# A change to a kernel

A Trainium2 kernel in raw Bass. Each change is traced through the code before it is run; then its result is given, and at the end why.

## The inputs

From the reference program:

~~~python
D_MODEL = 1024
BATCH = 1
SEQ = 512
DEPTH = 1
HEAD_DIM = 64
N_HEADS_A = 4
N_HEADS_C = 4
N_HEADS_D = 4
CONV_CH = 4 * HEAD_DIM
CONV_K = 3
MIX_WIDTH = (N_HEADS_A + N_HEADS_C + N_HEADS_D) * HEAD_DIM + CONV_CH
N_GROUPS = MIX_WIDTH // HEAD_DIM
BLOCK = 128
CMP_LEN = 32
CMP_STRIDE = 16
CMP_HIDDEN = 256
SEL_BLOCK = 64
N_SELECT = 16
NSA_WINDOW = 512
N_NSA_BRANCH = 3
DILATED_CONFIGS = ((128, 1), (512, 4), (2048, 16))
D_FF = -(-(8 * D_MODEL) // (3 * 256)) * 256
A_COLS = N_HEADS_A * HEAD_DIM + 6 * HEAD_DIM + N_NSA_BRANCH * N_HEADS_A
IN_COLS = A_COLS + 3 * CONV_CH + 3 * N_HEADS_C * HEAD_DIM + 3 * N_HEADS_D * HEAD_DIM
NEG_INF = -1e30
FORCE_SCORE = 1e6
RMS_EPS = 1e-6
D_SSM = 512
SSM_GROUP = 16
N_SSM_GROUPS = D_SSM // SSM_GROUP
SSM_STATE = 64
D_ATTN = D_MODEL - D_SSM
N_Q_HEADS = D_ATTN // HEAD_DIM
N_KV_HEADS = 2
Q_PER_KV = N_Q_HEADS // N_KV_HEADS
KV_DIM = N_KV_HEADS * HEAD_DIM
D_IN = D_SSM + D_ATTN + 2 * KV_DIM
WINDOW = 128
N_BUCKETS = 32
def setup_inputs(seed=0):
    out = dict(first_inputs(seed))
    for name, value in second_inputs(seed + 1).items():
        if name != "x":
            out[name + "_2"] = value
    return out
def setup_inputs(seed=0):
    import zlib
    import numpy as np
    out = dict(_drawn_inputs(seed))
    spreads = {}
    factors = {'b_gate': 2.833,
     'g_q_nsa': 8.0,
     'g_k_cmp': 8.0,
     'g_k_slc': 8.0,
     'g_k_win': 8.0,
     'pe_k_cmp': 6.826,
     'g_q_dil': 8.0,
     'g_k_dil': 7.6,
     'g_out': 3.765,
     'g_ffn': 5.037,
     'b_mod_2': 2.922,
     'norm1_w_2': 6.017,
     'lam_re_2': 64.0,
     'lam_im_2': 46.488,
     'log_dt_2': 55.248,
     'ssm_b_re_2': 64.0,
     'ssm_b_im_2': 64.0,
     'ssm_c_re_2': 64.0,
     'ssm_c_im_2': 59.232,
     'b_glu_2': 64.0,
     'q_norm_w_2': 8.0,
     'k_norm_w_2': 8.0,
     'sinks_2': 188.538,
     'out_norm_ssm_2': 63.76,
     'out_norm_attn_2': 63.328,
     'norm2_w_2': 16.169,
     'conv_b_2': 30.72,
     'rel_bias_2': 8.0}
    for name, (base, spread) in spreads.items():
        noise = np.random.default_rng([zlib.crc32(name.encode()), seed]).standard_normal(out[name].shape)
        drawn = base * np.exp(spread * noise) if base else spread * noise
        out[name] = jnp.asarray(drawn.astype(out[name].dtype))
    for name, factor in factors.items():
        out[name] = (out[name] * factor).astype(out[name].dtype)
    return out
~~~

## The kernel

This version passes the check below. Parts that the changes do not touch are left out, as marked.

~~~python
from contextlib import ExitStack
import numpy as np
import concourse.bass as bass
from concourse import mybir
F = mybir.dt.float32
R = mybir.dt.float32r
ACT = mybir.ActivationFunctionType
ALU = mybir.AluOpType
AX = mybir.AxisListType
P = 128
S = 512
D = 1024
KT = D // P
NT = S // P
HD = 64
CW = 2048
# ... lines 17 to 22 left out
TS = 4
NCK = S // TS
# ... lines 25 to 55 left out
class Chain:
    def __init__(self, eng, sem, start=0):
        self.eng, self.sem, self.n = eng, sem, start
    def link(self, ins):
        self.n += 1
        ins.then_inc(self.sem, 1)
        self.eng.wait_ge(self.sem, self.n)
    def mark(self, ins):
        self.n += 1
        ins.then_inc(self.sem, 1)
        return self.n
    def need(self, n):
        self.eng.wait_ge(self.sem, n)
# ... lines 69 to 106 left out
class Norm:
    def __init__(self, k, name, acc, root, bank):
        self.acc, self.root, self.bank = acc, root, bank
# ... lines 110 to 116 left out
    def add(self, eng, k, j):
        eng.wait_ge(self.squared, j + 1)
        if j == 1:
            ins = eng.tensor_tensor(self.acc[:, :], k.sq[:, 0, :], k.sq[:, 1, :], ALU.add)
        else:
            eng.wait_ge(self.added, j - 1)
            ins = eng.tensor_tensor(self.acc[:, :], self.acc[:, :], k.sq[:, j % 4, :], ALU.add)
# ... lines 124 to 138 left out
    act.activation(hi, src, ACT.Copy, scale=gain).then_inc(norm.rounded, 1)
# ... lines 140 to 143 left out
def shifted_dve(dve, k, scaled, rounded, split, x, gain, shift, xhi, xlo):
    def scale(j):
# ... lines 146 to 160 left out
class FeedForward:
# ... lines 162 to 199 left out
        k, n, bank = self.k, self.down_chunk(half, j), self.k.bank[4 + j % 2]
# ... lines 201 to 241 left out
    def act_up_conv(self, act, i, taps, bias):
# ... lines 243 to 245 left out
        for a, s in ((1, gate), (0, val)):
            act.activation(k.sq[:, s, :], k.bank[s][:, :], ACT.Identity, bias=bias[:, 2 * i + a:2 * i + a + 1],
                           scale=taps[:, 6 * i + 3 * a + 2:6 * i + 3 * a + 3]).then_inc(self.conved, 1)
# ... lines 249 to 272 left out
    def dve_down(self, dve, x, half, j, gain=None):
        k = self.k
        dve.wait_ge(k.w_used, self.down_chunk(half, j) + 1)
        if gain is None:
            ins = dve.tensor_tensor(x[:, j, :], x[:, j, :], k.bank[4 + j % 2][:, :], ALU.add)
        else:
            ins = dve.scalar_tensor_tensor(out=x[:, j, :], in0=k.bank[4 + j % 2][:, :], scalar=gain[:, j:j + 1],
                                           in1=x[:, j, :], op0=ALU.mult, op1=ALU.add)
        ins.then_inc(self.added, 1)
class Modulation:
# ... lines 283 to 311 left out
    def multiply(self, dve, steps):
        for e in range(self.at, min(self.at + steps, 8 * self.N)):
# ... lines 314 to 324 left out
            else:
                dve.wait_ge(self.step, e)
                ins = dve.scalar_tensor_tensor(out=acc, in0=w, scalar=self.c[:, j:j + 1], in1=acc,
# ... lines 328 to 352 left out
def attention(k, name, units, branches, sbank, tbank, obank, place):
    n = len(units)
    scored, biased, exped, normed, turned, moved, summed, stored = (
# ... lines 356 to 406 left out
    def dve_step(dve, chain, g):
        def bias(u):
# ... lines 409 to 428 left out
    def act_step(act, g):
        def exps(u):
            unit = units[u]
            act.wait_ge(biased, u + 1)
            act.activation(k.prob[:, u % 4, 0:unit.width], k.prob[:, u % 4, 0:unit.width], ACT.Exp,
                           bias=k.nmax[:, u:u + 1], scale=-1.0, accum_out=k.rsum[:, u:u + 1]).then_inc(exped, 1)
# ... lines 435 to 459 left out
def program(nc, io):
    root_ctx = ExitStack()
    with root_ctx:
# ... lines 463 to 468 left out
        k.sem = stage_sem
        def sb(name, shape, dt=F, ctx=root_ctx):
            return ctx.enter_context(nc.sbuf_tensor(name, shape, dt))
        k.bank = [root_ctx.enter_context(nc.psum_tensor(f"bank{i}", [P, 512], F)) for i in range(8)]
# ... lines 473 to 510 left out
        own = Own(dve_own)
# ... lines 512 to 519 left out
        def here():
            return (nc.sbuf_base + 31) // 32 * 32
        def over(name, shape, offset, dt=F):
            return nc.alloc_sbuf_tensor_at(name, shape, dt, offset=offset)
        TILE = 4 * S
        o_at = here()
# ... lines 526 to 553 left out
        k.sq = over("x_squares", [P, 4, S], prob_at)
# ... lines 555 to 631 left out
        with nc.Block() as block:
            @block.sync
            def _(sp):
                sp.dma_start(param[:, 0:KT], io["param"][:, 0:KT]).then_inc(gain_in, 16)
                for n in range(4):
                    part = slice(CW // 4 * n, CW // 4 * (n + 1))
# ... lines 638 to 662 left out
            def _(act):
# ... lines 664 to 675 left out
                def values_out(to, n, i0, i1):
                    w = in_width(n) // KT
                    for i in range(i0, i1):
                        last = act.activation(to[:, i, :], in_bank(n, i // 2)[:, 256 * (i % 2):256 * (i % 2) + w], ACT.Copy,
                                              scale=r_col[:, i:i + 1])
                    last.then_inc(stored_t, 1)
                for n in range(4):
                    part = slice(CW // 4 * n, CW // 4 * (n + 1))
# ... lines 684 to 705 left out
                act.activation(root16[:, :], k.bank[4][:, :], ACT.Ln, bias=eps_col[:, 0:1],
                               scale=1.0 / HD).then_inc(h_root, 1)
# ... lines 708 to 725 left out
                act.activation(sq_cmp[:, 1, 0:NCMP], k.bank[7][:, 0:NCMP], ACT.Ln, bias=eps_col[:, 0:1],
                               scale=1.0 / P).then_inc(c_root, 1)
# ... lines 728 to 753 left out
            def _(dve):
# ... lines 755 to 762 left out
                def features_out(n, t):
                    dve.wait_ge(*((tile_made, halves_made(n)) if t == 0 else (k.w_used, n + 1)))
                    tile = 2 * IN[n][1] + t
                    if tile in (T_QC, T_QC + 1):
                        ins = dve.scalar_tensor_tensor(out=proj[:, tile, :], in0=in_bank(n, t)[:, :], scalar=0.125,
                                                       in1=k.root[:, :], op0=ALU.mult, op1=ALU.mult)
                    else:
                        ins = dve.tensor_tensor(proj[:, tile, :], in_bank(n, t)[:, :], k.root[:, :], ALU.mult)
                    ins.then_inc(stored_f, 1)
                def table(h, d):
                    dve.scalar_tensor_tensor(out=tables[:, h, :], in0=c("dist"), scalar=2.0 ** -(2 * h + 1 + d),
                                             in1=c("dilated" if d else "causal"), op0=ALU.mult,
                                             op1=ALU.subtract).then_inc(tab_made, 1)
# ... lines 776 to 782 left out
                def cmp_bias():
                    dve.wait_ge(s_c, 1)
                    dve.wait_ge(ctab_made, 4)
                    for h in range(4):
                        a = NT * NCMP * (h // 2)
                        mark = chain.mark(dve.tensor_tensor(
# ... lines 789 to 792 left out
                    dve.tensor_tensor(pc16, pc16, cstat[:, 0, :].unsqueeze(2).broadcast_to([P, 16, NCMP]),
                                      ALU.subtract).then_inc(b_c, 1)
# ... lines 795 to 821 left out
                for kv in range(2):
                    rows = slice(HD * kv, HD * kv + HD)
                    toks = proj[rows, T_CV, :].rearrange("p (n l) -> p l n", l=16)
                    for par in range(2):
                        for half in range(2):
                            ins = dve.tensor_tensor(
# ... lines 828 to 866 left out
                for h in range(4):
                    dve.scalar_tensor_tensor(out=ctab[:, h, :], in0=c("cdist"), scalar=2.0 ** -(2 * h + 1),
                                             in1=c("cmask"), op0=ALU.mult, op1=ALU.subtract).then_inc(ctab_made, 1)
# ... lines 870 to 873 left out
                def convolve(t, part):
                    y = o_all[:, 2 + t, :]
                    chain.need(marks[-1])
                    if part == 0:
                        ins = dve.tensor_tensor(gated, proj[:, T_CC + t, :], proj[:, T_CU + t, :], ALU.mult)
                    elif part == 1:
                        ins = dve.tensor_scalar(y, gated, taps[:, t, 2:3], None, ALU.mult)
                    elif part < 4:
                        back = part - 1
                        ins = dve.scalar_tensor_tensor(out=y[:, back:S], in0=gated[:, 0:S - back],
                                                       scalar=taps[:, t, 2 - back:3 - back], in1=y[:, back:S],
                                                       op0=ALU.mult, op1=ALU.add)
                    else:
                        ins = dve.tensor_tensor(y, y, proj[:, T_CB + t, :], ALU.mult)
# ... lines 888 to 1077 left out
        st_even, st_odd, st_ln, st_keep, st_rest, st_exp, st_out, st_stored, st_later, st_masked, st_cap = (
            k.sem(f"stick_{w}") for w in ("scored_even", "scored_odd", "logged", "kept", "summed", "exped", "multiplied",
# ... lines 1080 to 1093 left out
        k.sq = sb("squares", [P, 4, S], ctx=mid_ctx)
# ... lines 1095 to 1097 left out
        powers = sb("b_powers", [P, TS, 2, 4, P], ctx=ssm_ctx)
        cols = sb("ssm_cols", [P, 21, 16], ctx=ssm_ctx)
        round_cols = sb("round_cols", [P, 2], ctx=ssm_ctx)
        twist_at = (nc.sbuf_base + 31) // 32 * 32
        twist = sb("ssm_products", [P, 2, S], ctx=ssm_ctx)
# ... lines 1103 to 1110 stand in the diff
        r2, r3 = Norm(k, "r2", square_sum, k.root, k.bank[6]), Norm(k, "r3", square_sum, k.root, k.bank[6])
        ffn = FeedForward(k, "ffn", GU, io["w_gu"], io["w_down"], xhi, xlo, hhi, hlo, following=2)
        gn_sq, gn_took, gn_log, gn_inv, gn_wide, gn_scaled, gn_hi, gn_lo, added1 = (
            k.sem(f"group_{w}") for w in ("squared", "taken", "logged", "inverted", "spread", "scaled",
# ... lines 1115 to 1121 left out
            return (k.bank[0], k.bank[1]) if t % 2 == 0 else (k.bank[6], k.bank[7])
        shift1, scale1, gate1, shift2, scale2, gate2 = (mods[:, 8 * n:8 * n + 8] for n in range(6))
# ... lines 1124 to 1129 stand in the diff
         FIMN) = range(21)
        with nc.Block() as block:
            @block.sync
            def _(sp):
                sp.dma_start(x[:, :, :], io["x"]).then_inc(x_in, 16)
                sp.wait_ge(st_out, 2)
                modulation.load(sp, 0)
# ... lines 1137 to 1142 stand in the diff
                        if modulation.turn_of(4 * (half - 1)) == n - GU - 4:
                            modulation.load(sp, half)
            @block.gpsimd
            def _(pool):
                chain = pool_chain(pool)
                def ts(out, a, s1, s2, op0, op1=None):
                    chain.link(pool.tensor_scalar(out, a, s1, s2, op0, op1) if op1 is not None
                               else pool.tensor_scalar(out, a, s1, s2, op0))
                def tt(out, a, b, op):
                    chain.link(pool.tensor_tensor(out, a, b, op))
                lam_im = pr("lam_im")
                pool.memset(round_cols[:, 0:1], ROUND)
                pool.memset(round_cols[:, 1:2], -ROUND)
                ts(col(LR), pr("lam_re"), -1e-4, None, ALU.min)
                pool.wait_ge(col_exp, 1)
                pool.tensor_tensor(col(XM), col(DT), col(LR), ALU.mult).then_inc(col_den, 1)
# ... lines 1159 to 1165 left out
                pool.tensor_scalar(col(RED), col(RED), 3.1415925, -3.1415925, ALU.min, ALU.max).then_inc(col_den, 1)
                pool.wait_ge(col_den, 2)
# ... lines 1168 to 1173 left out
                pool.tensor_tensor(col(DEN), col(DEN), col(T1), ALU.add).then_inc(col_den, 1)
# ... lines 1175 to 1197 left out
                pool.wait_ge(a_moved, 2)
# ... lines 1199 to 1209 left out
            def _(act):
                chain = act_chain(act)
                def logs(h):
# ... lines 1213 to 1220 left out
                    for u in range(UNITS):
                        chain.need(marks[u])
                        act.activation(t[u], t[u], ACT.Ln, bias=1.0).then_inc(st_ln, 1)
# ... lines 1224 to 1233 left out
                def log_mean(rows, bank, taken):
                    act.wait_ge(gn_took, taken)
                    act.activation(group_inv[rows, :], bank[rows, :], ACT.Ln, bias=eps_col[rows, 0:1],
                                   scale=1.0 / HD).then_inc(gn_log, 1)
                def inverse_root(rows, logged):
                    act.wait_ge(gn_log, logged)
                    act.activation(group_inv[rows, :], group_inv[rows, :], ACT.Exp, scale=-0.5).then_inc(gn_inv, 1)
# ... lines 1241 to 1260 left out
                for t in range(4):
# ... lines 1262 to 1268 left out
                    if t == 1:
                        act.wait_ge(col_den, 2)
                        act.activation(col(MAG), col(XM), ACT.Exp).then_inc(col_sin, 1)
                        act.preload_act_table_set("silu_and_others")
                        act.activation(col(SIN), col(RED), ACT.Sin).then_inc(col_sin, 1)
                        act.activation(col(HALFSIN), col(RED), ACT.Sin, scale=0.5).then_inc(col_sin, 1)
                        modulation.start(act)
# ... lines 1276 to 1281 stand in the diff
                        if half == 0 and i in (6, 8):
                            act.wait_ge(a_turned, i // 2 - 2)
# ... lines 1284 to 1297 stand in the diff
                chain = dve_chain(dve)
                def kept_logs(h):
                    for u in range(UNITS):
# ... lines 1301 to 1304 left out
                        chain.link(dve.scalar_tensor_tensor(out=t, in0=stick_bank(h, u)[:, unit_cols(u)], scalar=0.0,
# ... lines 1306 to 1336 left out
                def scale(e, j):
# ... lines 1338 to 1340 left out
                def split(e, j):
# ... lines 1342 to 1345 left out
                    dve.tensor_tensor(glo[:, j, :], o_all[:, j, :], ghi[:, j, :].bitcast(F),
                                      ALU.subtract).then_inc(gn_lo, 1)
# ... lines 1348 to 1378 left out
                own.dve = chain.n
# ... lines 1380 to 1387 left out
                        plain_rest(dve, r2, j, xlo[:, j, :], x[:, j, :], g_ffn[:, j:j + 1], xhi[:, j, :])
# ... lines 1389 to 1394 stand in the diff
                    for j in range(KT):
                        ffn.dve_down(dve, x, half, j)
# ... lines 1397 to 1408 stand in the diff
                def stick_scores(*heads):
# ... lines 1410 to 1507 left out
                for half in range(2):
                    for i in range(HALF * half, HALF * half + HALF):
# ... lines 1510 to 1512 left out
                        if half == 0 and i in (5, 7):
                            a = i // 2 - 2
                            pe.wait_ge(a_made, a + 1)
                            if a == 1:
                                pe.wait_ge(a_moved, 1)
# ... lines 1518 to 1522 left out
                    for j in range(KT):
# ... lines 1524 to 1529 stand in the diff
        gone(ffn_ctx)
        nc.clear_and_free_semaphores(block_sems)
        nc.all_engine_barrier()
# ... lines 1533 to 1543 stand in the diff
        kx2 = sb("kx2", [P, S], ctx=mix_ctx)
        k.nmax = sb("nmax2", [P, 32], ctx=mix_ctx)
        k.rsum = sb("rsum2", [P, 32], ctx=mix_ctx)
        xhi = over("xhi_in2", [P, KT, S], o_at, R)
# ... lines 1548 to 1554 stand in the diff
        prob2 = over("prob2", [P, 6, 260], xlo_at)
        probT2 = over("probT2", [P, 2, 256 * NT], xlo_at + 6240)
        square_b = over("square_b", [P, S], xlo_at + 4160)
        lag = over("lag_weights", [P, 4, TS, P], twist_at)
        states = [over("states0", [P, 2, 8, NCK], raw_at + 4 * TILE),
                  powers[:, 0:2, :, :, :].rearrange("p n a t c -> p n (a t) c")]
# ... lines 1561 to 1572 stand in the diff
                               "heads2_scaled", "heads2_done"))
        (sm_zhi, sm_zlo, sm_sig, sm_done, v_made, v_turned, v_summed, v_scanned, s_parts, s_made, lag_sum, lag_zero,
         lag_set, y_made, y_sum) = (k.sem(f"ssm_{w}") for w in (
             "z_rounded", "z_split", "sigmoid", "done", "inputs", "turned_in", "summed", "scanned", "parts", "states",
             "lag_sums", "lag_zeros", "lag_weights", "y", "y_sum"))
# ... lines 1578 to 1585 stand in the diff
        turn_bank = (k.bank[2], k.bank[7])
        o_bank = k.bank[3]
# ... lines 1588 to 1603 left out
        def steps_of(rows, b):
            return proj2[rows, b, :].rearrange("p (c t) -> p c t", t=TS)
        with nc.Block() as block:
# ... lines 1607 to 1613 stand in the diff
                    sp.wait_ge(k.w_lo, n - 1 if raw_of(n) == raw_of(n - 2) and raw_of(n - 1) != raw_of(n) else n)
                    sp.dma_start(k.raw[:, raw_of(n), :], src).then_inc(k.w_loaded[n % 2], 16)
                load(IN2 + 4, io["w_in2"][IN2_AT[4]])
                sp.wait_ge(rel_sb, 1)
# ... lines 1618 to 1625 stand in the diff
                load(GLU, io["w_glu"])
                load(OUT2, io["w_out2"][0])
# ... lines 1628 to 1634 stand in the diff
                chain = pool_chain(pool)
                def tt(out, a, b, op):
                    chain.link(pool.tensor_tensor(out, a, b, op))
# ... lines 1638 to 1644 stand in the diff
                    tt(both[1], ssm_c[:, 1, :, :], wide(ops[1]), ALU.mult)
                    tt(lift[:, a, :, 0, :], both[0], both[1], ALU.subtract)
                pool.sem_inc(c_taken, 1)
                for d in range(TS):
                    for a, other, op in ((0, 1, ALU.add), (1, 0, ALU.subtract)):
                        tt(both[0], lift[:, a, :, d, :], wide(ARE), ALU.mult)
                        tt(both[1], lift[:, other, :, d, :], wide(AIM), ALU.mult)
                        pool.tensor_tensor(lift[:, a, :, d + 1, :], both[0], both[1], op).then_inc(lifted, 1)
                        pool.wait_ge(lifted, 2 * d + a + 1)
                pool.wait_ge(lag_sum, 1)
                pool.memset(lag[:, :, :, :], 0.0).then_inc(lag_zero, 1)
                own.pool = chain.n
            @block.scalar
            def _(act):
# ... lines 1659 to 1662 left out
                    act.activation(k.whi[:, n % 2, :], k.raw[:, raw_of(n), :], ACT.Copy).then_inc(k.w_hi, 1)
                def first_tile(n, tile, bank):
# ... lines 1665 to 1687 stand in the diff
                def exps(p):
                    act.wait_ge(l_maxed, p + 1)
                    for r in range(2):
                        i, h, at, _ = local(p, r)
                        s, u = 2 * (p % 3) + r, 2 * p + r
                        act.activation(prob2[:, s, at:257], prob2[:, s, at:257], ACT.Exp, bias=k.nmax[:, u:u + 1],
# ... lines 1694 to 1703 left out
                def store(g):
# ... lines 1705 to 1731 stand in the diff
                next_weights(IN2 + 4)
                first_tile(IN2 + 3, 4, k.bank[0])
                act.wait_ge(evac2a, 4)
                square(1)
                act.wait_ge(evac2v, 4)
                square(2)
                act.wait_ge(h2_sum, 3)
                act.activation(root_a[0:96, :], k.bank[7][0:96, :], ACT.Ln, bias=eps_col[0:96, 0:1],
                               scale=1.0 / HD).then_inc(h2_root, 1)
                act.wait_ge(h2_root, 1)
                act.activation(root_a[0:96, :], root_a[0:96, :], ACT.Exp, scale=-0.5).then_inc(h2_inv, 1)
                next_weights(GLU)
                first_tile(IN2 + 4, 6, k.bank[0])
                act.wait_ge(evac2a, 5)
                square(3)
                act.wait_ge(evac2v, 5)
                square(4)
                act.wait_ge(h2_sum, 5)
                act.activation(root_b[0:64, :], k.bank[7][0:64, :], ACT.Ln, bias=eps_col[0:64, 0:1],
                               scale=1.0 / HD).then_inc(h2_root, 1)
                act.wait_ge(h2_root, 2)
                act.activation(root_b[0:64, :], root_b[0:64, :], ACT.Exp, scale=-0.5).then_inc(h2_inv, 1)
# ... lines 1754 to 1773 left out
                own.act = chain.n
            @block.vector
            def _(dve):
                chain = dve_chain(dve)
                def next_rest(n):
                    dve.wait_ge(k.w_hi, n + 1)
                    dve.tensor_tensor(k.wlo[:, n % 2, :], k.raw[:, raw_of(n), :], k.whi[:, n % 2, :].bitcast(F),
                                      ALU.subtract).then_inc(k.w_lo, 1)
# ... lines 1782 to 1807 stand in the diff
                        bank = in_banks[q][:, :].rearrange("p (b a c) -> p b a c", b=2, a=2)
                        here4, tiles = slice(q, q + 5, 4), slice(8 * pair + q, 8 * pair + q + 5, 4)
                        cos, sin = circle[:, tiles, 0, :], circle[:, tiles, 1, :]
# ... lines 1811 to 1815 left out
                    for a, op in ((0, ALU.add), (1, ALU.subtract)):
# ... lines 1817 to 1825 left out
                def spin_back(n, part):
# ... lines 1827 to 1838 left out
                    elif part == 4:
                        dve.wait_ge(s_parts, 4 * n + 4)
                        dve.tensor_tensor(st[:, 0, four, :], back_tmp[:, 0], back_tmp[:, 1], ALU.subtract).then_inc(s_made, 1)
# ... lines 1842 to 1851 left out
                def bias(p):
# ... lines 1853 to 1873 left out
                shifted_dve(dve, k, h3_scaled, h3_rounded, h3_split, x, lambda j: scale1[:, j:j + 1],
                            lambda j: shift1[:, j:j + 1], xhi, xlo)
                chain.link(modulation.finish(dve))
# ... lines 1877 to 1897 stand in the diff
                dve.wait_ge(k.w_used, IN2 + 3)
                dve.tensor_copy(v2[:, :, :], k.bank[7][:, :].rearrange("p (i n) -> p i n", n=P)).then_inc(evac2v, 1)
# ... lines 1900 to 1907 left out
                dve.wait_ge(rel_out, 16)
# ... lines 1909 to 1911 left out
                dve.wait_ge(rel_in, 16)
                chain.link(dve.tensor_copy(bias2[:, :, 256], pr("sinks")))
                second_tile(IN2 + 4, 7)
                dve.wait_ge(evac2a, 5)
                dve.wait_ge(evac2v, 5)
# ... lines 1917 to 1937 left out
            def _(pe):
# ... lines 1939 to 1946 left out
                def inputs(pair):
                    for b in (2 * pair, 2 * pair + 1):
                        for a in range(2):
                            for t in range(TS):
                                for q in range(4):
                                    r = slice(32 * q, 32 * q + 32)
                                    at = NCK * (2 * (b % 2) + a)
                                    mm = pe.matmul(in_banks[q][:, at:at + NCK], powers[r, TS - 1 - t, a, b, :],
                                                   steps_of(r, b)[:, :, t], start=(t == 0), stop=(t == TS - 1))
                    mm.then_inc(v_made, 1)
                def sums2(m, n):
                    pe.wait_ge(h2_sq, m + 1)
                    sq = head_squares2(m)
                    row = m if m < 3 else m - 3
                    group_sums(pe, k.bank[7], row, n, sq[:, :] if m in (0, 3, 4) else sq).then_inc(h2_sum, 1)
                def wide2(m):
                    pe.wait_ge(h2_inv, 1 if m < 3 else 2)
                    if m >= 2:
                        pe.wait_ge(h2_scaled, m)
# ... lines 1966 to 1972 stand in the diff
                        at = 32 * TS * (i // 4)
                        for a in range(2):
                            mm = pe.matmul(y_bank[r, at:at + 32 * TS], bt[:, a, 32 * i:32 * i + 32],
                                           lift[:, a, i, 0:TS, :].rearrange("p d n -> p (d n)"), start=(a == 0),
                                           stop=(a == 1))
                    mm.then_inc(lag_sum, 1)
                def lags(b):
# ... lines 1980 to 1982 left out
                    out = y_bank[:, :].rearrange("p (c t) -> p c t", t=TS)
# ... lines 1984 to 1987 left out
                def from_states(b):
                    pe.wait_ge(s_made, 2 * b + 2)
                    pe.wait_ge(lifted, 8)
# ... lines 1991 to 2031 left out
                pe_tiles(pe, k, IN2 % 2, [k.bank[t][:, :] for t in range(2)], xhi, xlo, h3_split).then_inc(k.w_used, 1)
                pe.wait_ge(hot_in, 32)
                pe.matmul(k.bank[3][0:8, 0:384], rel[:, :], hot[:, :], start=True, stop=True).then_inc(rel_made, 1)
                for a in range(2):
                    for t in range(4):
                        mm = pe.transpose(k.bank[4 + a][:, P * t:P * t + P], powers[:, 0, a, t, :], k.ident)
                    mm.then_inc(bt_made, 1)
                pe.wait_ge(k.w_lo, IN2 + 2)
                pe.wait_ge(evac2a, 1)
                features(IN2 + 1, 0).then_inc(half_made, 1)
                pe.wait_ge(evac2v, 1)
                features(IN2 + 1, 1).then_inc(k.w_used, 1)
                pe.wait_ge(rel_sb, 1)
                pe.wait_ge(bt_sb, 2)
# ... lines 2046 to 2048 left out
                pe.wait_ge(evac2a, 2)
                features(n, 0).then_inc(half_made, 1)
                pe.wait_ge(evac2v, 2)
# ... lines 2052 to 2062 left out
                pe.wait_ge(evac2a, 3)
                features(IN2 + 3, 0).then_inc(half_made, 1)
                features(IN2 + 3, 1).then_inc(k.w_used, 1)
                pe.wait_ge(k.w_lo, IN2 + 5)
                pe.wait_ge(evac2a, 4)
                features(IN2 + 4, 0, range(4))
                pe.wait_ge(evac2v, 4)
                for m in range(3):
                    sums2(m, 3)
                features(IN2 + 4, 0, range(4, KT)).then_inc(half_made, 1)
# ... lines 2073 to 2117 left out
        part = sb("out2_part", [P, 4, S], ctx=tail_ctx)
# ... lines 2119 to 2123 left out
        h6_scaled, h6_rounded, h6_split = k.sem("norm2_scaled"), k.sem("norm2_rounded"), k.sem("norm2_split")
        out_a, part_a, part_b, added_a, added_b, stored = (
            k.sem(f"out2_{w}") for w in ("attn", "attn_scaled", "ssm_scaled", "attn_added", "added",
# ... lines 2127 to 2130 left out
        with nc.Block() as block:
            @block.sync
            def _(sp):
                for n in range(OUT2 + 3, ffn2.last):
                    load_chunk(sp, k, n % 2, io["w_out2"][n - OUT2] if n < UP2 else ffn2.source(n), after_lo=n - 1)
                for j in range(KT):
                    sp.wait_ge(ffn2.added, KT + j + 1)
                    sp.dma_start(io["out"][:, j, :], x[:, j, :]).then_inc(stored, 16)
                sp.wait_ge(stored, 16 * KT)
            @block.gpsimd
            def _(pool):
                def add_attn(j):
                    pool.wait_ge(part_a, j + 1)
                    pool.tensor_tensor(x[:, j, :], x[:, j, :], part[:, j % 2, :], ALU.add).then_inc(added_a, 1)
# ... lines 2145 to 2158 left out
            def _(act):
# ... lines 2160 to 2173 left out
                for t in range(4):
                    act.activation(part[:, t, :], k.bank[t][:, :], ACT.Sigmoid,
                                   bias=pr("b_glu")[:, t:t + 1]).then_inc(sm_sig, 1)
# ... lines 2177 to 2204 left out
            def _(dve):
# ... lines 2206 to 2214 left out
                def from_ssm(c):
# ... lines 2216 to 2222 left out
                    for j in (2 * c, 2 * c + 1):
                        dve.wait_ge(part_b, j + 1)
                        dve.wait_ge(added_a, j + 1)
                        dve.tensor_tensor(x[:, j, :], x[:, j, :], part[:, 2 + j % 2, :], ALU.add).then_inc(added_b, 1)
                for t in range(4):
                    dve.wait_ge(sm_zhi, t + 1)
                    dve.tensor_tensor(zlo[:, t, :], y[:, t, :], zhi[:, t, :].bitcast(F),
                                      ALU.subtract).then_inc(sm_zlo, 1)
# ... lines 2231 to 2233 left out
                for t in range(4):
                    dve.wait_ge(sm_sig, t + 1)
                    dve.tensor_tensor(y[:, t, :], y[:, t, :], part[:, t, :], ALU.mult).then_inc(sm_done, 1)
# ... lines 2237 to 2317 left out
        for half in range(2):
# ... lines 2319 to 2341 left out
    return kept, const, np.tile(np.arange(S, dtype=np.float32), (P, 1)), spread.reshape(16, 8 * P).astype(np.float32), hot
def col(v):
    return v.reshape(-1, P).T
# ... lines 2345 to 2347 left out
def lay_out(a):
# ... lines 2349 to 2398 left out
    kept, const, time, spread, hot = constants()
# ... lines 2400 to 2419 left out
def kernel(**inputs):
# ... lines 2421 to 2424 left out
    io = {name: nc.dram_tensor(f"in_{name}", v.shape, F, kind="ExternalInput").ap() for name, v in arrays.items()}
    io["out"] = nc.dram_tensor("out_x", (P, KT, S), F, kind="ExternalOutput").ap()
    io["rel_scratch"] = nc.dram_tensor("rel_scratch", (8, P, 384), F, kind="Internal").ap()
# ... lines 2428 to 2430 left out
~~~

## The check

Each version is built for the chip and then run in the instruction-level simulator with its race detector on. The run must end, and the outputs must be finite and agree with the reference within bounds. A version can fail by a data race, a semaphore race, a deadlock, NaN or inf, wrong values, a read of memory that it has not written, or a refusal by the build. The simulator fills memory that was never written with NaN and refuses most reads of bytes that still belong to an earlier tile.

## Change 1, to the kernel above

~~~diff
--- before.py
+++ after.py
@@ -1103,8 +1103,10 @@
         ffn_ctx = ExitStack()
         a_rows = sb("a_rows", [P, 2, S], ctx=ffn_ctx)
         xhi = nc.alloc_sbuf_tensor_at("xhi_ffn1", [P, KT, S], R, offset=o_at)
+        circle_at = here()
         xlo = sb("xlo_ffn1", [P, KT, S], R, ffn_ctx)
         modulation = Modulation(k, io, sb, ffn_ctx, pr, mods, keep_sem)
+        time_at = here()
         hhi = over("hhi_half", [P, HALF, S], STICK_END, R)
         hlo = over("hlo_half", [P, HALF, S], STICK_END + HALF * TILE, R)
         ghi, glo = hhi[:, 0:KT, :], hlo[:, 0:KT, :]
@@ -1124,6 +1126,14 @@
         g_ffn = pr("g_ffn")
         b_in, col_exp, col_sin, col_den, col_inv, a_made, a_turned, a_moved = (
             k.sem(f"ssm_{w}") for w in ("b_in", "exponents", "sines", "denominator", "inverse", "wide", "turned", "rows"))
+        time_in, time_set, turned, angled, sined, half_sined, circled = (
+            k.sem(f"circle_{w}") for w in ("time_in", "time_set", "turns", "angles", "sines", "half_sines", "cosines"))
+        time = over("time", [P, S], time_at)
+        angles = over("angles", [P, 4, S], o_at)
+        half_sines = over("half_sines", [P, 2, S], o_at + 4 * TILE)
+        circle = over("cos_sin", [P, 16, 2, NCK], circle_at)
+        chunk_time = time[:, :].rearrange("p (c t) -> p c t", t=TS)[:, :, 0]
+        clock = k.bank[6][:, 0:NCK]
         def col(n):
             return cols[:, n, :]
         (LR, DT, XM, MAG, TURN, KK, RED, SIN, HALFSIN, COS, ARE, AIM, DEN, FRE, FIM, T1, TH_HI, TH_LO, LESS, MAGC,
@@ -1137,6 +1147,7 @@
                 modulation.load(sp, 1)
                 sp.dma_start(powers[:, 0, :, :, :], io["ssm_b"].rearrange("p (a t n) -> p a t n", a=2, t=4))\
                     .then_inc(b_in, 16)
+                sp.dma_start(time[:, :], io["time"]).then_inc(time_in, 16)
                 for n in range(GU, IN2 + 4):
                     load_chunk(sp, k, n % 2, ffn.source(n) if n < IN2 else io["w_in2"][IN2_AT[n - IN2]], after_lo=n - 1)
                     for half in range(2, 2 * modulation.N):
@@ -1276,6 +1287,23 @@
                         act.preload_act_table_set("natural_log_exp_and_others")
                 r2.act_root(act, KT, eps_col[:, 0:1])
                 act.preload_act_table_set("silu_and_others")
+                def turns(b):
+                    ang = angles[:, b, :]
+                    for q in range(4):
+                        mark = chain.mark(act.activation(
+                            ang[:, NCK * q:NCK * q + NCK], chunk_time, ACT.Identity, bias=round_cols[:, 0:1],
+                            scale=col(TURN)[:, 4 * b + q:4 * b + q + 1]))
+                    chain.need(mark)
+                    act.activation(ang, ang, ACT.Identity, bias=round_cols[:, 1:2]).then_inc(turned, 1)
+                def sines(b):
+                    ang, half_sine = angles[:, b, :], half_sines[:, b % 2, :]
+                    act.wait_ge(angled, b + 1)
+                    act.activation(circle[:, 4 * b:4 * b + 4, 1, :], ang.rearrange("p (t c) -> p t c", c=NCK), ACT.Sin,
+                                   scale=6.283185).then_inc(sined, 1)
+                    if b >= 2:
+                        act.wait_ge(circled, b - 1)
+                    chain.link(act.activation(half_sine, ang, ACT.Sin, scale=3.1415925))
+                    act.activation(half_sine, half_sine, ACT.Square).then_inc(half_sined, 1)
                 for half in range(2):
                     for i in range(HALF * half, HALF * half + HALF):
                         ffn.act_up(act, i)
@@ -1284,14 +1312,25 @@
                             act.activation(a_rows[:, i // 2 - 3, :], k.bank[6][:, :], ACT.Copy).then_inc(a_moved, 1)
                     for j in range(KT):
                         if half == 1:
-                            if j == 0:
-                                act.preload_act_table_set("natural_log_exp_and_others")
                             act.wait_ge(ffn.added, KT + j + 1)
                             r3.act_square(act, k, x[:, j, :], j)
                         if half == 0 or j < KT - 1:
                             ffn.act_weights(act, ffn.down_chunk(half, j) + 2)
+                        if half == 1:
+                            if j == 0:
+                                act.wait_ge(time_in, 16)
+                                act.wait_ge(col_den, 2)
+                                turns(0)
+                                turns(1)
+                            if j == 1:
+                                turns(2)
+                                turns(3)
+                            if 2 <= j < 6:
+                                sines(j - 2)
+                            if j == 5:
+                                act.preload_act_table_set("natural_log_exp_and_others")
                 r3.act_root(act, KT, eps_col[:, 0:1])
-                act.preload_act_table_set("trig_and_small")
+                own.act = chain.n
                 ffn.act_weights(act, ffn.down_chunk(1, KT - 1) + 2)
             @block.vector
             def _(dve):
@@ -1389,6 +1428,22 @@
                 dve.wait_ge(col_den, 3)
                 dve.reciprocal(col(DEN), col(DEN)).then_inc(col_inv, 1)
                 dve.wait_ge(r2.inverted, 1)
+                def angle(b):
+                    ang = angles[:, b, :]
+                    dve.wait_ge(turned, b + 1)
+                    for part, op in ((TH_HI, ALU.subtract), (TH_LO, ALU.add)):
+                        for q in range(4):
+                            a = ang[:, NCK * q:NCK * q + NCK]
+                            mark = chain.mark(dve.scalar_tensor_tensor(
+                                out=a, in0=clock, scalar=col(part)[:, 4 * b + q:4 * b + q + 1], in1=a,
+                                op0=ALU.mult, op1=op))
+                        chain.need(mark)
+                    dve.tensor_scalar(ang, ang, 0.5, -0.5, ALU.min, ALU.max).then_inc(angled, 1)
+                def cosine(b):
+                    dve.wait_ge(half_sined, b + 1)
+                    half_sine = half_sines[:, b % 2, :].rearrange("p (t c) -> p t c", c=NCK)
+                    dve.tensor_scalar(circle[:, 4 * b:4 * b + 4, 0, :], half_sine, -2.0, 1.0, ALU.mult, ALU.add)\
+                        .then_inc(circled, 1)
                 for half in range(2):
                     for i in range(HALF * half, HALF * half + HALF):
                         ffn.dve_up(dve, i, k.root[:, :], lambda: modulation.multiply(dve, modulation.UP // 2))
@@ -1397,12 +1452,23 @@
                         if half == 0 or j < KT - 1:
                             ffn.dve_weights(dve, ffn.down_chunk(half, j) + 2)
                         modulation.multiply(dve, modulation.DOWN)
+                        if half == 1:
+                            if j == 1:
+                                dve.wait_ge(time_in, 16)
+                                dve.wait_ge(a_moved, 2)
+                                dve.tensor_copy(clock, chunk_time).then_inc(time_set, 1)
+                                dve.wait_ge(time_set, 1)
+                            if 1 <= j < 5:
+                                angle(j - 1)
+                            if 3 <= j < 7:
+                                cosine(j - 3)
                         if half == 0 and j == KT - 1:
                             modulation.finish_early(dve)
                         if half == 1 and j == 1:
                             dve.wait_ge(modulation.early, 1)
                             dve.scalar_tensor_tensor(out=scale1, in0=scale1, scalar=1.0, in1=pr("norm1"), op0=ALU.add,
                                                      op1=ALU.mult)
+                own.dve = chain.n
                 ffn.dve_weights(dve, ffn.down_chunk(1, KT - 1) + 2)
             @block.tensor
             def _(pe):
@@ -1524,6 +1590,7 @@
                         ffn.pe_down(pe, half, j)
                         modulation.reduce_after(pe, turn)
                         turn += 1
+                pe.wait_ge(angled, 4)
                 r3.pe_sum(pe, k, KT - 2, [KT - 1])
                 for n in range(modulation.AT_END, modulation.N):
                     modulation.reduce(pe, n)
@@ -1533,11 +1600,11 @@
         GLU, OUT2 = IN2 + 5, IN2 + 6
         mix_ctx = ExitStack()
         bt = sb("b_turned", [P, 2, S], ctx=mix_ctx)
+        circle = sb("cos_sin_kept", [P, 16, 2, NCK], ctx=mix_ctx)
         proj2 = sb("proj2", [P, 9, S], ctx=mix_ctx)
         v2 = sb("v2", [P, NT, P], ctx=mix_ctx)
         y = o_all
         lift = sb("c_lifted", [P, 2, 16, TS + 1, 32], ctx=mix_ctx)
-        circle = sb("cos_sin", [P, 16, 2, NCK], ctx=mix_ctx)
         bias_at = here()
         bias2 = sb("bias2", [P, 8, 257], ctx=mix_ctx)
         kx2_at = here()
@@ -1548,7 +1615,6 @@
         xlo_at = here()
         xlo = sb("xlo_in2", [P, KT, S], R, mix_ctx)
         ssm_c = over("ssm_c", [P, 2, 16, 32], bias_at)
-        time = over("time", [P, S], bias_at + 2 * TILE)
         hot = over("hot", [33, 384], bias_at + 3 * TILE)
         rel_rows = over("rel_rows", [8, 384], kx2_at)
         rel = over("rel", [33, 8], kx2_at + 3 * S)
@@ -1561,12 +1627,11 @@
         spin_tmp = k.sq[:, :, :].rearrange("p (a s) (t c) -> p a (s t) c", a=2, c=NCK)
         back_tmp = k.sq[:, :, :].rearrange("p n (t c) -> p n t c", c=NCK)
         root_a, root_b = k.root, square_sum
-        hot_in, rel_made, rel_sb, rel_out, rel_in, c_taken, time_set = (
-            k.sem(w) for w in ("hot_in", "rel_made", "rel_copied", "rel_out", "rel_in", "ssm_c_taken", "time_set"))
+        hot_in, rel_made, rel_sb, rel_out, rel_in, c_taken = (
+            k.sem(w) for w in ("hot_in", "rel_made", "rel_copied", "rel_out", "rel_in", "ssm_c_taken"))
         h3_scaled, h3_rounded, h3_split = k.sem("in2_scaled"), k.sem("in2_rounded"), k.sem("in2_split")
-        evac2a, evac2v, half_made, c_in, bt_made, bt_sb, lifted, turned, angled, sined, half_sined, circled = (
-            k.sem(w) for w in ("in2_stored_a", "in2_stored_v", "in2_half", "ssm_c_in", "b_turned", "b_copied", "c_lifted",
-                               "turns", "angles", "sines", "half_sines", "circle"))
+        evac2a, evac2v, half_made, c_in, bt_made, bt_sb, lifted = (
+            k.sem(w) for w in ("in2_stored_a", "in2_stored_v", "in2_half", "ssm_c_in", "b_turned", "b_copied", "c_lifted"))
         h2_sq, h2_sum, h2_root, h2_inv, h2_wide, h2_scaled, h2_done = (
             k.sem(w) for w in ("heads2_squared",
                                "heads2_summed", "heads2_rooted", "heads2_inverted", "heads2_spread",
@@ -1578,8 +1643,6 @@
         l_scored, l_zero, l_biased, l_maxed, l_exped, l_inverted, l_normed, l_turned, l_moved, l_summed, l_stored = (
             k.sem(f"local_{w}") for w in ("scored", "zero_columns", "biased", "maxed", "exped", "inverted", "normed",
                                           "turned", "moved", "summed", "stored"))
-        chunk_time = time[:, :].rearrange("p (c t) -> p c t", t=TS)[:, :, 0]
-        clock = k.bank[6][:, 0:NCK]
         y_bank = k.bank[6]
         in_banks = (k.bank[2], k.bank[3], k.bank[4], k.bank[5])
         score_bank = ((k.bank[4], k.bank[5]), (k.bank[0], k.bank[1]))
@@ -1607,7 +1670,6 @@
             @block.sync
             def _(sp):
                 sp.dma_start(ssm_c[:, :, :, :], io["ssm_c"].rearrange("p (a t n) -> p a t n", a=2, t=16)).then_inc(c_in, 16)
-                sp.dma_start(time[:, :], io["time"]).then_inc(c_in, 16)
                 sp.dma_start(hot[:, :], io["hot"]).then_inc(hot_in, 16)
                 sp.dma_start(rel[:, :], io["rel_bias"]).then_inc(hot_in, 16)
                 def load(n, src):
@@ -1618,8 +1680,6 @@
                 sp.dma_start(io["rel_scratch"], rel_rows[:, :].unsqueeze(1).broadcast_to([8, P, 384])).then_inc(rel_out, 16)
                 sp.wait_ge(rel_out, 16)
                 sp.wait_ge(rel_made, 1)
-                sp.wait_ge(time_set, 1)
-                sp.wait_ge(turned, 4)
                 sp.wait_ge(c_taken, 1)
                 sp.dma_start(bias2[:, :, 0:256], bass.AP(io["rel_scratch"].tensor, io["rel_scratch"].offset + P - 1,
                                                          [[383, P], [P * 384, 8], [1, 256]])).then_inc(rel_in, 16)
@@ -1628,7 +1688,7 @@
                 load(OUT2 + 2, io["w_out2"][2])
                 sp.wait_ge(y_made, 2)
                 load_chunk(sp, k, 1, io["w_out2"][1], after_lo=OUT2)
-                sp.wait_ge(c_in, 32)
+                sp.wait_ge(c_in, 16)
                 sp.wait_ge(rel_in, 16)
             @block.gpsimd
             def _(pool):
@@ -1638,7 +1698,7 @@
                 def wide(n):
                     return col(n).unsqueeze(2).broadcast_to([P, 16, 32])
                 both = [twist[:, n, :].rearrange("p (t h) -> p t h", h=32) for n in range(2)]
-                pool.wait_ge(c_in, 32)
+                pool.wait_ge(c_in, 16)
                 pool.wait_ge(h3_split, KT)
                 for a, ops in ((0, (FRE, FIM)), (1, (FIMN, FRE))):
                     tt(both[0], ssm_c[:, 0, :, :], wide(ops[0]), ALU.mult)
@@ -1665,23 +1725,6 @@
                     if n > IN2:
                         act.wait_ge(half_made, n - IN2)
                     act.activation(proj2[:, tile, :], bank[:, :], ACT.Copy).then_inc(evac2a, 1)
-                def turns(b):
-                    ang = k.sq[:, 2 * (b % 2), :]
-                    if b >= 2:
-                        act.wait_ge(circled, b - 1)
-                    for q in range(4):
-                        mark = chain.mark(act.activation(
-                            ang[:, NCK * q:NCK * q + NCK], chunk_time, ACT.Identity, bias=round_cols[:, 0:1],
-                            scale=col(TURN)[:, 4 * b + q:4 * b + q + 1]))
-                    chain.need(mark)
-                    act.activation(ang, ang, ACT.Identity, bias=round_cols[:, 1:2]).then_inc(turned, 1)
-                def sines(b):
-                    ang, half = k.sq[:, 2 * (b % 2), :], k.sq[:, 2 * (b % 2) + 1, :]
-                    act.wait_ge(angled, b + 1)
-                    act.activation(circle[:, 4 * b:4 * b + 4, 1, :], ang.rearrange("p (t c) -> p t c", c=NCK), ACT.Sin,
-                                   scale=6.283185).then_inc(sined, 1)
-                    chain.link(act.activation(half, ang, ACT.Sin, scale=3.1415925))
-                    act.activation(half, half, ACT.Square).then_inc(half_sined, 1)
                 def square(m):
                     act.activation(head_squares2(m)[:, :] if m in (0, 3, 4) else head_squares2(m), proj2[:, HEADS2[m], :],
                                    ACT.Square).then_inc(h2_sq, 1)
@@ -1705,27 +1748,16 @@
                     act.wait_ge(l_summed, g + 1)
                     act.activation(y[:, 4 + g, :], o_bank[:, :], ACT.Copy).then_inc(l_stored, 1)
                 shifted_act(act, k, h3_scaled, h3_rounded, lambda j: shift1[:, j:j + 1], xhi)
-                act.wait_ge(c_in, 32)
-                act.wait_ge(h3_split, KT)
-                turns(0)
-                turns(1)
                 act.wait_ge(k.w_used, IN2 + 1)
                 first_tile(IN2, 0, k.bank[0])
                 next_weights(IN2 + 2)
                 act.wait_ge(rel_made, 1)
                 act.activation(rel_rows[:, :], k.bank[3][0:8, 0:384], ACT.Copy).then_inc(rel_sb, 1)
-                sines(0)
                 for a in range(2):
                     act.wait_ge(bt_made, a + 1)
                     act.activation(bt[:, a, :], k.bank[4 + a][:, :], ACT.Copy).then_inc(bt_sb, 1)
-                sines(1)
                 first_tile(IN2 + 1, 2, k.bank[0])
-                turns(2)
-                turns(3)
                 next_weights(IN2 + 3)
-                sines(2)
-                sines(3)
-                act.preload_act_table_set("natural_log_exp_and_others")
                 first_tile(IN2 + 2, 8, k.bank[0])
                 act.wait_ge(evac2a, 3)
                 square(0)
@@ -1782,26 +1814,9 @@
                 def second_tile(n, tile):
                     dve.wait_ge(k.w_used, n + 1)
                     dve.tensor_copy(proj2[:, tile, :], k.bank[1][:, :]).then_inc(evac2v, 1)
-                def angle(b):
-                    ang = k.sq[:, 2 * (b % 2), :]
-                    dve.wait_ge(turned, b + 1)
-                    for part, op in ((TH_HI, ALU.subtract), (TH_LO, ALU.add)):
-                        for q in range(4):
-                            a = ang[:, NCK * q:NCK * q + NCK]
-                            mark = chain.mark(dve.scalar_tensor_tensor(
-                                out=a, in0=clock, scalar=col(part)[:, 4 * b + q:4 * b + q + 1], in1=a,
-                                op0=ALU.mult, op1=op))
-                        chain.need(mark)
-                    dve.tensor_scalar(ang, ang, 0.5, -0.5, ALU.min, ALU.max).then_inc(angled, 1)
-                def cosine(b):
-                    dve.wait_ge(half_sined, b + 1)
-                    half = k.sq[:, 2 * (b % 2) + 1, :].rearrange("p (t c) -> p t c", c=NCK)
-                    dve.tensor_scalar(circle[:, 4 * b:4 * b + 4, 0, :], half, -2.0, 1.0, ALU.mult, ALU.add)\
-                        .then_inc(circled, 1)
                 def spin(pair):
                     st = states[pair]
                     dve.wait_ge(v_made, pair + 1)
-                    dve.wait_ge(circled, 4)
                     if pair:
                         dve.wait_ge(v_summed, 2)
                     for q in range(4):
@@ -1877,21 +1892,10 @@
                 chain.link(dve.scalar_tensor_tensor(out=scale2, in0=scale2, scalar=1.0, in1=pr("norm2"), op0=ALU.add,
                                                     op1=ALU.mult))
                 chain.link(dve.tensor_scalar(g_heads2[:, 0:4], g_heads2[:, 0:4], HD ** -0.5, None, ALU.mult))
-                dve.wait_ge(c_in, 32)
-                dve.tensor_copy(clock, chunk_time).then_inc(time_set, 1)
-                dve.wait_ge(time_set, 1)
-                angle(0)
-                angle(1)
                 second_tile(IN2, 1)
                 next_rest(IN2 + 2)
-                cosine(0)
-                cosine(1)
-                angle(2)
-                angle(3)
                 second_tile(IN2 + 1, 3)
                 next_rest(IN2 + 3)
-                cosine(2)
-                cosine(3)
                 dve.wait_ge(k.w_lo, IN2 + 4)
                 spin(0)
                 scan(0)
@@ -1966,7 +1970,6 @@
                     row, roots = (m, root_a) if m < 3 else (m - 3, root_b)
                     group_spread(pe, wide_bank[m][:, :], row, roots).then_inc(h2_wide, 1)
                 def lag_weights():
-                    pe.wait_ge(angled, 4)
                     pe.wait_ge(lifted, 6)
                     for i in range(16):
                         r = slice(32 * (i % 4), 32 * (i % 4) + 32)
~~~

### Trace

1. Hunks in order.
 - 1103: `circle_at` (taken where `xlo_ffn1` begins) and `time_at` (taken after `modulation`).
 - 1124: seven semaphores; overlays `time`, `angles` and `half_sines` (on `o_at`), `circle` (on `circle_at`); `clock` in bank 6.
 - 1137: DMA of `time`, semaphore `time_in`.
 - 1276/1284: ACT gets `turns` and `sines`, called in the second half's down loop; table loads move; `own.act` is set.
 - 1389/1397: DVE gets `angle` and `cosine`; `clock` is written; `own.dve` is set again.
 - 1524: PE waits `angled` 4 before `r3.pe_sum`.
 - 1533/1548: `cos_sin_kept` is allocated second in `mix_ctx`; the old `time` goes.
 - 1561–1966: the old semaphores, functions, calls and waits leave the mixing block; `c_in` drops from 32 to 16.

2. Does the new `circle` land where the bytes were written? In the first stage `a_rows` [P,2,S] takes 2·512·4 = 4096 B, and `circle_at = here()` comes next. After `gone(ffn_ctx)` the first `mix_ctx` allocation is `bt` [P,2,S], also 4096 B, and `cos_sin_kept` follows. With the same base, both start at base+4096. Size is 16·2·128·4 = 16384 B, equal to `xlo_ffn1` (8·512·4), so the early writes stay inside `xlo_ffn1`. `bt` ends exactly at `circle`; `proj2` begins after it. The read uses another name, but the bytes are written, and the move leaves `bias_at` unchanged because only the order of the members differs.

3. Are xhi and xlo dead when overwritten? ACT's first write to `angles` is at half 1, j=0, after `act.wait_ge(ffn.added, KT + j + 1)` = 9. DVE increments `added` after `dve.wait_ge(k.w_used, self.down_chunk(half, j) + 1)`, which PE raises after down chunk (1,0). PE issues that after every up product of half 1, and the Trainium skill's TensorE page says matmuls complete in program order. So PE's last xhi and xlo reads precede. `circle` is first written at j=2, later still.

4. `angles` is 4 tiles at `o_at`, `half_sines` 2 tiles at `o_at + 4*TILE`: 6 tiles inside xhi's 8. `half_sines` alternates by b%2. b=2 waits `circled` 1 (cosine 0 has read slot 0); b=3 waits 2. Each angle block has its own slot. The next `o_at` user, `xhi_in2`, is written after the barrier. No overlap remains.

5. Does the wait order form a cycle?
 - ACT j=0: added 9, then turns 0 and 1. ACT j=1: added 10, then turns 2 and 3.
 - DVE j=1: `dve_down` raises added to 10 first, then `angle(0)` needs turned 1. DVE j=2: `angle(1)` needs 2.
 - ACT j=2: added 11 (DVE j=2), angled 1.
 - DVE j=3: added 12, `angle(2)` needs turned 3, `cosine(0)` needs half_sined 1 from ACT j=2.
 - ACT j=3: angled 2. DVE j=4: `angle(3)` needs 4, `cosine(1)` needs 2.
 - ACT j=4: added 13, angled 3, circled 1. ACT j=5: added 14, angled 4, circled 2.
 - DVE j=5 and 6: half_sined 3 and 4.
 ACT's `act_weights` comes before its `sines` in each trip and DVE's `dve_weights` before its `angle`, so weights at j never depend on the circle work of the same trip. PE waits `angled` 4 only after its last `pe_down`; DVE gives that at j=4. No cycle.

6. Bank 6. DVE writes `clock` after `dve.wait_ge(a_moved, 2)`: both ACT copies out of bank 6 are done, and PE's transposes before them. `dve.wait_ge(r2.inverted, 1)` came before the loop. Readers are the eight products per `angle`; the next PE writer, `r3.pe_sum`, waits `angled` 4. Modulation's reductions have their bank in left-out lines. `clock` is fp32, so a legal VectorE PSUM write, and each product takes only one tensor from PSUM (`clock`), with `a` in SBUF. `time_set` orders the copy before its first read on DVE.

7. Operands from Pool. `round_cols` is set by two memsets, and ACT waits `col_den` 2, which a later Pool instruction raises. Each Q7 core runs its share in order and an instruction completes only when all eight are done, as the Trainium skill's GPSIMD page has it, so the memsets are in. TURN, TH_HI and TH_LO are written in left-out lines. DVE reads TH_HI and TH_LO after `col_den` 3 and `a_moved` 2, the latter following Pool through `a_made` and PE. A write after Pool's own `a_moved` wait would escape this, but no printed line shows one.

8. `time`: SP issues it after `sp.wait_ge(st_out, 2)`, the same wait that guards the first modulation load just below it. ACT and DVE both wait `time_in` 16. Whether `time_at` + 2048 stays below `STICK_END`, where `hhi` begins, depends on the modulation's size and `STICK_END`, both left out. This stays open.

9. Activation sets. Sin already runs after `preload_act_table_set("silu_and_others")` at t==1, so that set likely holds it; Identity and Square are filler functions. `natural_log_exp_and_others` is loaded at j==5 after `sines(3)`, ahead of `r3.act_root`. In the mixing block the first special functions printed are Ln and Exp, so that set is still right. Angles are clamped to ±0.5, so the Sin argument is at most 3.1415925.

10. Chains. `turns`, `sines` and `angle` now advance the chain counts in the first block, and `own.act = chain.n` and `own.dve = chain.n` follow the loops, so the next block's counts start at the real semaphore value. DVE's earlier `own.dve` is overwritten.

11. Removed waits in the mixing block.
 - `c_in` now receives one DMA, 16; both printed waits say 16.
 - The bias2 DMA overwrites `ssm_c` and `hot`: `c_taken` and `rel_made` remain.
 - `act.wait_ge(h3_split, KT)` is gone, but `act.wait_ge(k.w_used, IN2 + 1)` follows PE products that consumed h3_split.
 - `circled` 4 before `spin`: the circle comes from the previous block; `k.sq` has lost its angle users, and `v_made` stands after the input projection.
 - `angled` 4 in `lag_weights`: bank 6 has no `clock` in this block.

12. Does DVE see all of `circle`? Cosines are its own, and `half_sined` 4 follows ACT's last Sin in queue order; the block end and `nc.all_engine_barrier()` separate the stages. `sined` has no waiter among the printed lines, before or after, so its clear rests on the block's end.

13. Weighing: no printed line gives a fault. The riskiest access is the read of `cos_sin_kept` under a second name, closed by `bt` and `a_rows` having equal size with `circle` next in each stage. Open points are the room for `time` below `STICK_END` and where Pool writes TH_HI and TH_LO; an overlap or late write there would be a race. The forecast is a pass.

Verdict before the run: it passes the check (chance of passing: 77 in 100).

### Result

The version read memory that it had not written, or went out of bounds.

~~~text
RuntimeError: Attempt to read data for sbuf tensor cos_sin_kept (id: 79) accessed memory that's potentially conflicting with
  - cos_sin_2342 (line 523, 
~~~

## Trying a fix

The message, cut after "(line 523, ", refuses a read through `cos_sin_kept` (id 79) of bytes tied to `cos_sin_2342`. Line 523 belongs to that earlier tensor and is likely the allocation inside `over`. The first stage writes sines and cosines through `circle = over("cos_sin", ...)`. The change then rebinds the name by `circle = sb("cos_sin_kept", ...)`, which nothing writes, and `spin` reads `circle[:, tiles, 0, :]` through it. Equal addresses (`a_rows` and `bt` both take 4096 B) do not transfer ownership, so step 2's acceptance of another name fails. A repair must read through the writing handle while still reserving its 16384 B. Dropping only the rebinding does both; a copy would need more space and a wait. No other printed result is handed across the stages under a new name.

~~~diff
--- before.py
+++ after.py
@@ -1601,5 +1601,5 @@
         mix_ctx = ExitStack()
         bt = sb("b_turned", [P, 2, S], ctx=mix_ctx)
-        circle = sb("cos_sin_kept", [P, 16, 2, NCK], ctx=mix_ctx)
+        sb("cos_sin_kept", [P, 16, 2, NCK], ctx=mix_ctx)
         proj2 = sb("proj2", [P, 9, S], ctx=mix_ctx)
         v2 = sb("v2", [P, NT, P], ctx=mix_ctx)
~~~

`circle` keeps naming the tensor that ACT and DVE wrote, so `spin` reads bytes owned by its own handle. The unnamed allocation still holds the same 16384 B, so `proj2` and every later address stay put. The remaining risk is an offset difference between the stages, or a fault behind this read, such as a missing order in the mixing block after the waits were removed. The equal sizes and the stage barrier make a pass likely. Chance of passing: 86 in 100.

The patched version passed the check.

The run passes and confirms that the reads need the writing handle; it was not run on a chip. With equal stage bases the addresses are the same, so the patch quiets the check while the program does the same as before. It gives up no overlap or wait.

## Why change 1 failed

The deciding rule is the check's own: the simulator "refuses most reads of bytes that still belong to an earlier tile", even where the new tensor starts at the same address as the old one. Before the change, `circle` was allocated, written and read in the mixing stage through one tensor, so the rule was met. On a chip the bytes would be the same under either name if both stages start at one base, so likely only the checker objects.

The trace in hindsight. Step 2 went wrong: "The read uses another name, but the bytes are written". It noticed the change of name and closed on address equality alone. Ownership by tensor had to be tested as well: `turns`, `sines`, `angle` and `cosine` had all moved to the earlier stage, which left no printed writer behind the new name. Step 13 named this very access as the riskiest and closed it by equal sizes again.

Step 9 calls Identity and Square filler functions. The Trainium skill's page on ScalarE's activation LUTs names copy and identity among the fillers; for Square the step gave no ground.

The order and semaphore traces of steps 3, 5 and 6 agree with the printed code, and the patched version keeps that order.

To carry over. When data is carried from one stage to the next in place, check that the later reads go through the tensor that wrote the bytes; a fresh allocation at the same address is a new, unwritten tile to this simulator.
